# A change to a kernel

A Trainium2 kernel in raw Bass. Each change is traced through the code before it is run; then its result is given, and at the end why.

## The inputs

From the reference program:

~~~python
D_MODEL = 1024
BATCH = 1
SEQ = 512
DEPTH = 2
N_MIXERS = 2
N_CONV = (DEPTH + 1) // 2
N_ATTN = DEPTH // 2
CONV_WIDTH = 31
N_HEADS = 16
HEAD_DIM = D_MODEL // N_HEADS
BLOCK_Q = 128
PEER_HEADS = 8
PEER_DQ = 256
PEER_DQH = PEER_DQ // 2
N_KEYS = 128
N_EXPERTS = N_KEYS * N_KEYS
PEER_TOPK = 16
PEER_CHUNK = 128
ADA_CHUNKS = 6
EPS = 1e-6
kernel_name = 'hybrid_conv_stickbreak_peer_adaln'
_drawn_inputs = setup_inputs
def setup_inputs(seed: int = 0) -> dict:
    key = jax.random.key(seed)
    ks = jax.random.split(key, 24)
    D = D_MODEL
    n = jax.random.normal
    f = jnp.float32
    inv = D ** -0.5
    return {
        'x': n(ks[0], (BATCH, SEQ, D), f),
        'c': n(ks[1], (BATCH, D), f),
        'ada_w': n(ks[2], (DEPTH, D, ADA_CHUNKS * D), f) * (0.5 * inv),
        'ada_b': n(ks[3], (DEPTH, ADA_CHUNKS * D), f) * 0.01,
        'norm_mix_g': 1.0 + 0.02 * n(ks[4], (DEPTH, D), f),
        'norm_ffn_g': 1.0 + 0.02 * n(ks[5], (DEPTH, D), f),
        'cv_w_in': n(ks[6], (N_CONV, D, 2 * D), f) * inv,
        'cv_b_in': n(ks[7], (N_CONV, 2 * D), f) * 0.01,
        'cv_w_dw': n(ks[8], (N_CONV, CONV_WIDTH, D), f) * CONV_WIDTH ** -0.5,
        'cv_b_dw': n(ks[9], (N_CONV, D), f) * 0.01,
        'cv_ln_g': 1.0 + 0.02 * n(ks[10], (N_CONV, D), f),
        'cv_ln_b': n(ks[11], (N_CONV, D), f) * 0.01,
        'cv_w_out': n(ks[12], (N_CONV, D, D), f) * inv,
        'cv_b_out': n(ks[13], (N_CONV, D), f) * 0.01,
        'sb_w_qkv': n(ks[14], (N_ATTN, D, 3 * N_HEADS * HEAD_DIM), f) * inv,
        'sb_w_o': n(ks[15], (N_ATTN, N_HEADS * HEAD_DIM, D), f) * (N_HEADS * HEAD_DIM) ** -0.5,
        'pk_w_q': n(ks[16], (DEPTH, D, PEER_HEADS * PEER_DQ), f) * inv,
        'pk_keys': n(ks[17], (DEPTH, PEER_HEADS, 2, N_KEYS, PEER_DQH), f) * PEER_DQH ** -0.5,
        'pk_u': n(ks[18], (DEPTH, N_EXPERTS, D), f) * inv,
        'pk_v': n(ks[19], (DEPTH, N_EXPERTS, D), f),
        'final_g': 1.0 + 0.02 * n(ks[20], (D,), f),
    }
def setup_inputs(seed=0):
    import zlib
    import numpy as np
    out = dict(_drawn_inputs(seed))
    spreads = {}
    factors = {'norm_mix_g': 2.736,
     'cv_b_in': 4.221,
     'cv_b_dw': 3.205,
     'cv_ln_g': 2.922,
     'cv_ln_b': 4.126,
     'cv_b_out': 3.014,
     'final_g': 2.939}
    for name, (base, spread) in spreads.items():
        noise = np.random.default_rng([zlib.crc32(name.encode()), seed]).standard_normal(out[name].shape)
        drawn = base * np.exp(spread * noise) if base else spread * noise
        out[name] = __import__('jax').numpy.asarray(drawn.astype(out[name].dtype))
    for name, factor in factors.items():
        out[name] = (out[name] * factor).astype(out[name].dtype)
    return out
~~~

## The kernel

This version passes the check below. Parts that the changes do not touch are left out, as marked.

~~~python
from contextlib import ExitStack, contextmanager
import concourse.bass as bass
from concourse import mybir
F32 = mybir.dt.float32
I32 = mybir.dt.int32
U32 = mybir.dt.uint32
ALU = mybir.AluOpType
ACT = mybir.ActivationFunctionType
AX = mybir.AxisListType
P = 128
D = 1024
SEQ = 512
DEPTH = 2
KB = D // P
TILES = SEQ // P
HALF = 2 * P
# ... lines 17 to 20 left out
PH = 8
NK = 128
# ... lines 23 to 26 left out
NC = 256
CHUNK = KB * NC
UR = 8
VR = 4
BATCH = 8
# ... lines 32 to 39 left out
COLS = {}
_at = 0
for _name, _n in (("c", KB), ("g_mix", DEPTH * KB), ("g_ffn", DEPTH * KB), ("b_in", 2 * KB), ("w_dw", KB * WIDTH),
                  ("b_dw", KB), ("ln_g", KB), ("ln_b", KB)):
    COLS[_name] = (_at, _n)
    _at += _n
N_COLS = _at
ADA_CHUNKS = 6 * D // NC
# ... lines 48 to 66 stand in the diff
        self.engine, self.sem, self.met, self.count, self.static = engine, sem, met, 0, 0
    def apart(self):
        self.engine.sem_inc(self.met, 1)
    def __call__(self, instruction):
        instruction.then_inc(self.sem, 1)
        self.count = self.count + 1
        self.static += 1
        self.engine.wait_ge(self.sem, self.count)
    def behind(self, instruction):
        instruction.then_inc(self.sem, 1)
        self.engine.wait_ge(self.sem, self.count)
        self.count = self.count + 1
        self.static += 1
    def free(self, instruction):
        instruction.then_inc(self.sem, 1)
        self.count = self.count + 1
        self.static += 1
    def settle(self):
        self.engine.wait_ge(self.sem, self.count)
# ... lines 86 to 92 left out
        self.count, self.static = base + times * per, static + times * per
assert GROUP * ROUND <= 512 and BATCHES % 2 == 0 and SPARE * QUAD == GROUP and QUAD * ROUND == HALF
def build(nc, a, out):
    with ExitStack() as ctx:
# ... lines 97 to 100 left out
        def sem(name):
            return ctx.enter_context(nc.semaphore(name))
# ... lines 103 to 106 left out
        u_rows = sb("u_rows", [P, UR, D])
        v_rows = sb("v_rows", [P, VR, D])
        weights = sb("weights", [P, 2, CHUNK])
# ... lines 110 to 117 left out
        ada_rows = sb("ada_rows", [P, NC])
        ada_bias = sb("ada_bias", [ADA_CHUNKS, NC])
        ident = sb("ident", [P, P])
        strips = sb("strips", [P, STRIP])
# ... lines 122 to 146 left out
        gate_max = sb("gate_max", [P, 2, 2, PH])
        gate_sum = sb("gate_sum", [P, 2, 2, PH])
        gate_inv = sb("gate_inv", [P, 2, 2, PH])
        xn = scratch[:, 0:D]
        qs = scratch[:, D:2 * D].rearrange("p (s n) -> p s n", s=2)
        y_tmps = scratch[:, 2 * D:3 * D].rearrange("p (c n) -> p c n", c=2)
        y_tmp = scratch[:, 2 * D + 512:3 * D]
        hot2 = scratch[:, 0:2 * GROUP * NK].rearrange("p (s t n) -> p s t n", s=2, t=GROUP)
        hot1 = scratch[:, 2 * GROUP * NK:2 * GROUP * (NK + ROUND)].rearrange("p (s t n) -> p s t n", s=2, t=GROUP)
# ... lines 156 to 163 stand in the diff
        h_w = u_rows[:, 6:8, :].rearrange("p r n -> p (r n)").rearrange("p (k t) -> p k t", k=KB)
        columns_of = [h_t, h_w]
        keys_t = region[:, 0:4096].rearrange("p (k t) -> p k t", k=KB)
# ... lines 167 to 171 left out
        PAST = WIDTH - 1
# ... lines 173 to 180 left out
        rank_room = [[r[:, tt * 1024:(tt + 1) * 1024] for tt in range(2)]
                     for r in (region[:, 10240:12288], u_rows[:, 2:4, :].rearrange("p r n -> p (r n)"))]
        gates_0 = region[:, SPARE * HALF:].rearrange("p (i t) -> p i t", t=HALF)
        gates_1 = region[:, 0:ROUND * HALF].rearrange("p (q i r) -> p q i r", i=ROUND, r=QUAD)
        out_e = [ps(f"out_e{i}") for i in range(4)]
        acc = [ps("acc0"), ps("acc1")]
        mid = [ps("mid0"), ps("mid1")]
        mean, var = out_e[1][:, 0:HALF], out_e[2][:, 0:HALF]
        def col(name, i=None, n=1):
            at, size = COLS[name]
            return cols[:, at:at + size] if i is None else cols[:, i + at:i + at + n]
        cols_in, x_in, b_out_in, g_ffn_in, final_in, keys_in = map(
            sem, ("cols_in", "x_in", "b_out_in", "g_ffn_in", "final_in", "keys_in"))
# ... lines 194 to 201 stand in the diff
                  "rows_ready", "rows_done"))
        root_ready, rstd_ready, xn_ready, xn_t_full, h_t_ready, h_rows_ready = map(
            sem, ("root_ready", "rstd_ready", "xn_ready", "xn_t_full", "h_t_ready", "h_rows_ready"))
        conv_ready, mean_full, centred, squared, var_full, dev_ready, normed, silu_ready = map(
            sem, ("conv_ready", "mean_full", "centred", "squared", "var_full", "dev_ready", "normed", "silu_ready"))
        scores_full, scores_ready = map(sem, ("scores_full", "scores_ready"))
        best_ready, exp_ready, picks_ready = map(sem, ("best_ready", "exp_ready", "picks_ready"))
        z_full, sigs_ready, a_ready, a_t_full, a_t_ready, o_full, o_ready = map(
            sem, ("z_full", "sigs_ready", "a_ready", "a_t_full", "a_t_ready", "o_full", "o_ready"))
        u_in = [sem(f"u_in{i}") for i in range(UR)]
        v_in = [sem(f"v_in{i}") for i in range(VR)]
        u_used, v_used = sem("u_used"), sem("v_used")
        dots_ready, gelu_ready, acts_ready, x_dense, x_gather = map(
            sem, ("dots_ready", "gelu_ready", "acts_ready", "x_dense", "x_gather"))
        utab_in = [sem(f"utab_in{i}") for i in range(2)]
        vtab_in = [sem(f"vtab_in{i}") for i in range(2)]
        picks_t_full, picks_t_ready, hots_ready, gates_full, gates_ready = map(
            sem, ("picks_t_full", "picks_t_ready", "hots_ready", "gates_full", "gates_ready"))
        e_dots_full, e_gelu_ready, e_act_ready, vtab_used, e_out_full = map(
            sem, ("e_dots_full", "e_gelu_ready", "e_act_ready", "vtab_used", "e_out_full"))
        act_steps, dve_steps, pool_steps = sem("act_steps"), sem("dve_steps"), sem("pool_steps")
        pool_waits_met, dve_waits_met = sem("pool_waits_met"), sem("dve_waits_met")
        out_ready, stored = sem("out_ready"), sem("stored")
# ... lines 225 to 233 stand in the diff
            return ((l * 2 + which) * 2 + h) * 2 + tt
        N_NORMS = 4 * 2 * DEPTH
        PK = {(l, h): half_no(l, h) * 8 for l in range(DEPTH) for h in range(2)}
# ... lines 237 to 239 left out
            return (l * ROUNDS + g) * ROUND + i
        @block.sync
        def _(sp):
# ... lines 243 to 257 stand in the diff
                                 ).then_inc(utab_in[s], 16)
                def v_in_(i, s):
# ... lines 260 to 266 stand in the diff
                u_in_(2, 0)
                def pair(i, more):
                    for s in range(2):
                        n = i * 2 + s + dense_no(l, 0)
                        if s == 0 or more:
                            sp.wait_ge(e_dots_full, n)
                            u_in_(i * 2 + (s + 1), 1 - s)
                        sp.wait_ge(vtab_used, n - 1)
                        v_in_(i * 2 + s, s)
# ... lines 276 to 296 stand in the diff
                    tables(0)
                if at == ("qkv", 1, 0, QKV[1]):
                    sp.wait_ge(e_act_ready, NK)
                    sp.dma_start(g_ffn_row, a["g_ffn"][1, :].partition_broadcast(P)).then_inc(g_ffn_in, 16)
                if at == ("qkv", 1, 0, QKV[5]):
                    sp.wait_ge(u_used, 2 * PICKS + U_CREDIT)
                    sp.dma_start(sub_keys, a["keys1"]).then_inc(keys_in, 16)
            tables(1)
            sp.wait_ge(e_act_ready, DEPTH * NK)
            sp.dma_start(final_row, a["final_g"].partition_broadcast(P)).then_inc(final_in, 16)
            for t in range(TILES):
                sp.wait_ge(out_ready, t + 1)
                sp.dma_start(out[t * P:(t + 1) * P, :], x[:, t, :]).then_inc(stored, 16)
            sp.wait_ge(stored, 16 * TILES)
        @block.gpsimd
        def _(pool):
# ... lines 313 to 334 left out
            def u_row(q, b, par, r):
                pool.wait_ge(u_used, (b + q * BATCHES) * BATCH + (r + 1 + U_CREDIT - UR))
# ... lines 337 to 339 left out
            def v_row(q, b, par, r):
                pool.wait_ge(v_used, (b + q * BATCHES) * BATCH + (r + 1 + V_CREDIT - VR))
                steps.apart()
                nc.gpsimd.indirect_dma_start(v_rows[:, r % VR, :], None, a["pk_v"], bass.IndirectOffsetOnAxis(
                    ap=idx_now[:, 1, par, r:r + 1], axis=0)).then_inc(v_in[r % VR], 16)
# ... lines 345 to 357 left out
            for q in range(2 * DEPTH):
                if q % 2 == 0:
                    l = q // 2
                    pool.wait_ge(picks_ready, 4 * l + 4)
                    pool.wait_ge(scores_full, PK[l, 1] + 8)
# ... lines 363 to 371 left out
        def _(pe):
            pe.sem_inc(acc_free, CREDIT)
            pe.sem_inc(scores_ready, CREDIT)
# ... lines 375 to 381 stand in the diff
            def by_token(stage, l, h, i, lhs, bias=None):
                w, to = chunk_in(stage, l, h, i)
                for tt in range(2):
                    if bias is not None:
                        nc.tensor.matmul(to[:, tt * NC:(tt + 1) * NC], ones_row[0:1, :], bias[0:1, i * NC:(i + 1) * NC],
                                         start=True, stop=False)
                    for k in range(KB):
                        last = nc.tensor.matmul(to[:, tt * NC:(tt + 1) * NC], lhs(k, tt), w[:, k * NC:(k + 1) * NC],
                                                start=k == 0 and bias is None, stop=k == KB - 1)
                last.then_inc(acc_full, 1)
            def by_channel(stage, l, h, i):
                w, to = chunk_in(stage, l, h, i)
                for c in range(2):
                    for k in range(KB):
                        last = nc.tensor.matmul(to[:, c * HALF:(c + 1) * HALF], w[:, k * NC + c * P:k * NC + (c + 1) * P],
                                                columns_of[h][:, k, :], start=k == 0, stop=k == KB - 1)
                last.then_inc(acc_full, 1)
# ... lines 399 to 411 left out
            def ada_chunk(n, chunk, to, first):
                window = STRIP - 1 - n
                for k in range(KB):
                    at = k % STRIPS * STRIP
                    last = nc.tensor.matmul(to[at:at + STRIP, 0:NC], c_pad[:, k, window:window + STRIP],
# ... lines 417 to 426 stand in the diff
                                 ).then_inc(ada_full, 1)
# ... lines 428 to 450 stand in the diff
                    for k in (2 * i, 2 * i + 1):
                        last = nc.tensor.matmul(mean, ones_mean[:, :], c_ts[h][:, k, :], start=k == 0, stop=k == KB - 1)
                if i == KB // 2 - 1:
# ... lines 454 to 466 left out
            def score(l, h, i):
                n = i + PK[l, h]
                pe.wait_ge(acc_free, free("pk", l, h, i))
                pe.wait_ge(scores_ready, n + 1)
                for tt in range(2):
                    for c in range(2):
                        at = tt * 2 * NK + c * NK
                        last = nc.tensor.matmul(mid[i % 2][:, at:at + NK], qs[:, i % 2, c * HALF + tt * P:c * HALF + (tt + 1) * P],
                                                sub_keys[:, i * (2 * NK) + c * NK:i * (2 * NK) + (c + 1) * NK], start=True, stop=True)
                last.then_inc(scores_full, 1)
            def select(l, h, between={}):
                normed_columns(l, h, 1)
# ... lines 479 to 486 stand in the diff
                        between[i]()
                score(l, h, PH - 1)
            def project(h, j, kind):
                if kind < 2:
                    by_channel("qkv", 1, h, kind * 4 + j)
                else:
                    by_token("qkv", 1, h, 8 + j, lambda k, tt: columns_of[h][:, k, tt * P:(tt + 1) * P])
            def first_attention():
                def logits(head):
                    p, e = head // 2, head % 2
                    if head % 4 == 0:
                        pe.wait_ge(acc_free, free("qkv", 1, 0, 4 + head // 4))
                    if head >= 2:
                        pe.wait_ge(sigs_ready, 2 * head - 2)
                    for tt in range(2):
                        n = (tt + 1) * P
                        nc.tensor.matmul(out_e[2 * e][:, tt * P:tt * P + n], q_t[e * HD:(e + 1) * HD, p, tt * P:(tt + 1) * P],
# ... lines 504 to 514 left out
                def head_out(head):
                    p, e = head // 2, head % 2
                    if head % 4 == 0:
                        pe.wait_ge(acc_free, free("qkv", 1, 0, 8 + head // 4))
# ... lines 519 to 536 left out
            def second_attention():
                pe.wait_ge(acc_free, free("qkv", 1, 1, QKV[-1]))
# ... lines 539 to 574 left out
            def peer(l):
                pe.wait_ge(picks_ready, 4 * l + 4)
                pe.wait_ge(mod_ready, 3)
                for m in range(3):
                    for tt in range(2):
                        src = pick_key[:, tt, m, :] if m < 2 else pick_gate[:, 0, tt, :]
                        at = m * HALF + tt * P
# ... lines 582 to 627 left out
                v_block(NK // 2 - 1, 0)
                v_block(NK // 2 - 1, 1)
                for c in range(4):
# ... lines 631 to 642 stand in the diff
            normed_columns(0, 0, 0)
            for i in range(8):
# ... lines 645 to 680 stand in the diff
            norm(1, 0, 1)
            select(1, 0)
            normed_columns(1, 1, 0)
# ... lines 684 to 692 left out
        def _(act):
# ... lines 694 to 697 left out
            def roots(h, t):
                for tt in range(2):
                    steps(nc.scalar.activation(xn[:, :], x[:, t + tt, :], ACT.Square, accum_out=sumsq[:, h, tt:tt + 1]))
                nc.scalar.activation(root[:, h, :], sumsq[:, h, :], ACT.Sqrt, scale=1.0 / D, bias=eps_col[:, :]).then_inc(root_ready, 1)
            def scaled(h, tt):
                nc.scalar.activation(xn[:, :], x[:, 2 * h + tt, :], ACT.Copy, scale=rstd[:, h, tt:tt + 1]).then_inc(xn_ready, 1)
            def squares(l, h, which):
                if which:
                    act.wait_ge(acc_free, free("out", l, h, 3))
                elif l == 0:
                    act.wait_ge(x_in, 16)
# ... lines 709 to 711 left out
            def norm(l, h, which):
                act.wait_ge(mod_ready, 3 if l else 1 + which)
                act.wait_ge(rstd_ready, norm_no(l, h, which, 0) // 2 + 1)
                for tt in range(2):
# ... lines 716 to 719 left out
                    for g in range(2):
                        act.wait_ge(xn_t_full, 2 * n + g + 1)
                        for j in range(4):
                            k = 4 * g + j
                            last = nc.scalar.activation(columns_of[h][:, k, tt * P:(tt + 1) * P], mid[g][:, j * P:(j + 1) * P],
# ... lines 725 to 738 stand in the diff
                                     bias=col("b_in", i)).then_inc(acc_free, 1)
            def square_dev(h):
                for n, blocks in enumerate(quarters):
# ... lines 742 to 746 left out
            def silu(h):
                for k in range(KB):
                    if k % (KB // 2) == 0:
                        act.wait_ge(normed, 2 * h + k // (KB // 2) + 1)
                    last = nc.scalar.activation(c_ts[h][:, k, :], c_ts[h][:, k, :], ACT.Silu, scale=col("ln_g", k), bias=col("ln_b", k))
# ... lines 752 to 758 stand in the diff
                      values[:, 2 * h:2 * h + 2, j * NC:(j + 1) * NC])[kind]
                nc.scalar.activation(to, two, ACT.Copy).then_inc(acc_free, 1)
            def first_attention():
                def sigmoids(head):
                    e = head % 2
                    for tt in range(2):
                        n = (tt + 1) * P
                        act.wait_ge(z_full, 2 * head + 2)
                        for to, sign in ((stay, -1), (beta, 1)):
                            last = nc.scalar.activation(to[:, e, tt, 0:n], out_e[2 * e][:, tt * P:tt * P + n], ACT.Sigmoid,
                                                        scale=sign * HD ** -0.5)
                        last.then_inc(sigs_ready, 1)
                def weights_t(head):
                    e = head % 2
                    for tt in range(2):
                        n = (tt + 1) * P
                        act.wait_ge(a_t_full, 2 * head + 2)
                        nc.scalar.activation(a_t[:, e, 0:tt + 1, tt * P:(tt + 1) * P],
                                             out_e[2 * e + 1][:, tt * P:tt * P + n].rearrange("p (j q) -> p j q", q=P), ACT.Copy
                                             ).then_inc(a_t_ready, 1)
                def head_out(head):
                    p, e = head // 2, head % 2
                    act.wait_ge(o_full, head + 1)
                    nc.scalar.activation(q_t[e * HD:(e + 1) * HD, p:p + 1, :],
                                         mid[e][e * HD:(e + 1) * HD, 0:HALF].unsqueeze(1), ACT.Copy).then_inc(o_ready, 1)
# ... lines 784 to 793 left out
            def second_attention():
                def sigmoids(head, e):
                    for tt in range(2):
                        n = (2 + tt + 1) * P
                        act.wait_ge(z_full, (head + HEADS) * 2 + (tt + 1))
                        for to, sign in ((stay, -1), (beta, 1)):
                            last = nc.scalar.activation(to[:, e, tt, 0:n], out_e[2 * e + tt][:, 0:n], ACT.Sigmoid, scale=sign * HD ** -0.5)
                        last.then_inc(sigs_ready, 1)
                def head_out(head, p, e, more):
                    if more:
                        sigmoids(head + 1, 1 - e)
                    for tt in range(2):
                        n = (2 + tt + 1) * P
                        act.wait_ge(a_t_full, (head + HEADS) * 2 + (tt + 1))
                        nc.scalar.activation(a_t[:, e, 0:n // P, tt * P:(tt + 1) * P],
                                             acc[tt][:, 0:n].rearrange("p (j q) -> p j q", q=P), ACT.Copy).then_inc(a_t_ready, 1)
                    act.wait_ge(o_full, head + (HEADS + 1))
                    nc.scalar.activation(q_t[e * HD:(e + 1) * HD, bass.ds(p, 1), :],
                                         mid[e][e * HD:(e + 1) * HD, 0:HALF].unsqueeze(1), ACT.Copy).then_inc(o_ready, 1)
                sigmoids(0, 0)
                with act.Fori(0, PAIRS - 1) as p:
                    for e in range(2):
                        head_out(p * 2 + e, p, e, True)
                for e in range(2):
# ... lines 818 to 824 stand in the diff
                                     mid[i % 2][:, :].rearrange("p (t n) -> p t n", t=2), ACT.Copy).then_inc(scores_ready, 1)
            def select(l, h, between={}):
                for i in range(PH):
# ... lines 828 to 832 left out
                take_scores(l, h, PH - 1)
# ... lines 834 to 838 left out
            def row_gelu(q, b):
                act.wait_ge(dots_ready, b + (q * BATCHES + 1))
                at = bass.ds(b * BATCH, BATCH)
                nc.scalar.activation(acts[:, at], dots[:, at], ACT.Gelu).then_inc(gelu_ready, 1)
            def peer(l):
                act.wait_ge(picks_t_full, l + 1)
                nc.scalar.activation(pick_t[:, 0:2, :].rearrange("p m t -> p (m t)"), mid[0][:, :], ACT.Copy)
                nc.scalar.activation(pick_t[:, 2, :], mid[1][:, 0:HALF], ACT.Copy).then_inc(picks_t_ready, 1)
# ... lines 847 to 861 left out
                for g in range(ROUNDS):
                    q = 2 * l + g
                    def blocks(b):
                        for n in range(PER_BATCH):
                            act.wait_ge(e_dots_full, b * PER_BATCH + (dense_no(l, g) + n + 1))
                            nc.scalar.activation(e_act[:, n % 2, :], acc[n % 2][:, 0:HALF], ACT.Gelu).then_inc(e_gelu_ready, 1)
# ... lines 868 to 875 left out
            def ada(part):
                act.wait_ge(ada_full, part + 1)
                nc.scalar.activation(ada_rows[:, :], out_e[part % 2][:, 0:NC], ACT.Copy).then_inc(ada_ready, 1)
            squares(0, 0, 0)
            squares(0, 1, 0)
            ada(0)
            norm(0, 0, 0)
            glu(0, 0)
            glu(0, 1)
            norm(0, 1, 0)
            for i in range(2, 8):
                glu(0, i)
# ... lines 888 to 906 stand in the diff
            norm(1, 0, 0)
# ... lines 908 to 914 stand in the diff
            norm(1, 0, 1)
            select(1, 0)
            for j in range(4):
# ... lines 918 to 937 left out
        def _(dve):
# ... lines 939 to 946 left out
            def spread_columns(part):
                dve.wait_ge(cols_full, part + 1)
                columns = mid[part % 2][:, 0:2 * ADA_CHUNKS].rearrange("p (c m k) -> p m k c", c=2, m=6)
                norms = ((0, 0, "g_mix"), (2, 3, "g_ffn"))[part:part + 1] or ((0, 0, "g_mix"), (2, 3, "g_ffn"))
                for to, m, _ in norms:
                    for r in range(2):
                        steps(nc.vector.tensor_copy(mod_cols[:, to + r, :].rearrange("p (k c) -> p k c", c=2), columns[:, m + r]))
                for to, _, g in norms:
                    last = stt_op(out=mod_cols[:, to + 1, :], in0=mod_cols[:, to + 1, :], scalar=1.0,
                                  in1=col(g, part // 2 * KB, KB), op0=ALU.add, op1=ALU.mult)
                last.then_inc(mod_ready, 1)
            def scale_row(l):
                dve.wait_ge(rows_ready, 8 * (l + 1))
# ... lines 960 to 962 left out
            def gather_rows(l, tt):
                dve.wait_ge(xn_ready, norm_no(l, 1, 1, tt) + 1)
# ... lines 965 to 971 stand in the diff
                steps(tt_op(both, acc[m % 2][:, :].rearrange("p (t n) -> p t n", t=2),
                            g1_row[:, at].unsqueeze(1).to_broadcast([P, 2, NC]), ALU.mult))
                to = x[:, 2 * h:2 * h + 2, at]
                tt_op(to, to, both, ALU.add).then_inc(acc_free, 1)
                dve.wait_ge(acc_free, free("out", l, h, i))
            def conv(h, i, taps):
                if taps[0] == 0:
                    for k in (2 * i, 2 * i + 1):
                        dve.wait_ge(acc_free, free("glu", 0, h, k))
                    now = u_t[:, 2 * i:2 * i + 2, PAST + h * HALF:PAST + (h + 1) * HALF]
                    steps(tt_op(now, now, c_ts[h][:, 2 * i:2 * i + 2, :], ALU.mult))
                for j in taps:
                    for k in (2 * i, 2 * i + 1):
                        to = c_ts[h][:, k, :]
                        seen = u_t[:, k, h * HALF + j:h * HALF + j + HALF]
                        tap = col("w_dw", k * WIDTH + j)
                        if j == 0:
                            steps.behind(ts_op(to, seen, tap, col("b_dw", k), ALU.mult, ALU.add))
# ... lines 990 to 1025 left out
            def rank(l, h, head):
# ... lines 1027 to 1041 left out
                def list_(tt, c):
                    at = head * (2 * NK) + c * NK
                    return scores[h][:, tt, at:at + NK]
                dve.wait_ge(scores_ready, PK[l, h] + head + 1 + CREDIT)
# ... lines 1046 to 1098 left out
            def weigh(q, b):
                dve.wait_ge(gelu_ready, b + (q * BATCHES + 1))
                at = bass.ds(b * BATCH, BATCH)
                tt_op(acts[:, at], acts[:, at], pick_gate[:, 1, q % 2, at], ALU.mult).then_inc(acts_ready, 1)
                dve.wait_ge(acts_ready, b + (q * BATCHES + 1))
            def v_add(q, b, r):
                n = (b + q * BATCHES) * BATCH + r
                dve.wait_ge(v_in[r % VR], (b + q * BATCHES) * (16 * BATCH // VR) + 16 * (r // VR + 1))
# ... lines 1107 to 1109 left out
            def add_gather(g, c):
                half = slice(c * 512, (c + 1) * 512)
                steps(tt_op(y_tmp[:, :], y[:, half], g2_row[:, half], ALU.mult))
                steps(tt_op(x[:, 2 + g, half], x[:, 2 + g, half], y_tmp[:, :], ALU.add))
            def peer(l):
                dve.wait_ge(picks_t_ready, l + 1)
                def hots(g, i, s):
# ... lines 1117 to 1123 left out
                    tt_op(hot2[:, s, :, :], iota_keys[:, :].unsqueeze(1).to_broadcast(full),
                          pick_t[:, 1, tokens].unsqueeze(2).to_broadcast(full), ALU.is_equal).then_inc(hots_ready, 1)
# ... lines 1126 to 1133 left out
                for g in range(ROUNDS):
                    q = 2 * l + g
                    steps(nc.vector.memset(y[:, :], 0.0))
                    dve.wait_ge(gates_ready, (l * ROUNDS + g + 1) * GROUPS + CREDIT)
# ... lines 1138 to 1160 left out
                    dve.wait_ge(gates_ready, (l + 1) * ROUNDS * GROUPS + CREDIT)
                    if g == ROUNDS - 1:
                        dve.wait_ge(e_out_full, l + 1)
                        for tt in range(2):
                            for c in range(2):
                                steps.behind(tt_op(y_tmps[:, c, :], out_e[2 * tt + c][:, :], g2_row[:, c * 512:(c + 1) * 512], ALU.mult))
                            for c in range(2):
                                half = slice(c * 512, (c + 1) * 512)
# ... lines 1169 to 1294 left out
~~~

## The check

Each version is built for the chip and then run in the instruction-level simulator with its race detector on. The run must end, and the outputs must be finite and agree with the reference within bounds. A version can fail by a data race, a semaphore race, a deadlock, NaN or inf, wrong values, a read of memory that it has not written, or a refusal by the build. The simulator fills memory that was never written with NaN and refuses most reads of bytes that still belong to an earlier tile.

## Change 1, to the kernel above

~~~diff
--- before.py
+++ after.py
@@ -48,19 +48,16 @@
 STRIP = 32
 STRIPS = P // STRIP
 NOW = 8
-ASIDE = NOW - 2
 QKV = [kind * 4 + j for j in range(4) for kind in range(3)]
-def beside(stage, half, count, first):
-    return [c for i in range(count) for c in ((stage, 0, half, i), ("ada", 1, 0, first + i))]
-CHAIN = ([("ada", 0, 0, 0), ("ada", 0, 0, 1)] +
-         [c for i in range(8) for c in (("glu", 0, 0, i), ("ada", 0, 0, NOW + 2 * i), ("ada", 0, 0, NOW + 2 * i + 1))] +
-         [("glu", 0, 1, i) for i in range(8)] +
-         beside("out", 0, 4, 0) + beside("pk", 0, 8, 4) + beside("out", 1, 4, 12) + beside("pk", 1, 8, 16) +
-         [(*c[:2], h, i) for h in range(2) for c, k in ((("qkv", 1), QKV), (("out", 1), range(4)), (("pk", 1), range(8)))
-          for i in k])
+CHAIN = ([("glu", 0, h, i) for h in range(2) for i in range(8)] +
+         [(c, 0, h, i) for h in range(2) for c, k in (("out", 4), ("pk", 8)) for i in range(k)] +
+         [(c, 1, h, i) for h in range(2) for c, k in (("qkv", QKV), ("out", range(4)), ("pk", range(8))) for i in k])
 NUMBER = {_c: _n for _n, _c in enumerate(CHAIN)}
-IN_ACC = {_c: _n for _n, _c in enumerate(_c for _c in CHAIN if _c[0] != "ada")}
-OF_ADA = {_c: _n for _n, _c in enumerate(_c for _c in CHAIN if _c[0] == "ada")}
+BESIDE = ({("glu", 0, 0, _i): [(0, NOW + 2 * _i), (0, NOW + 2 * _i + 1)] for _i in range(8)} |
+          {("glu", 0, 1, _i): [(1, _i)] for _i in range(8)} | {("out", 0, 0, _i): [(1, 8 + _i)] for _i in range(4)} |
+          {("pk", 0, 0, _i): [(1, 12 + _i)] for _i in range(8)} | {("out", 0, 1, _i): [(1, 20 + _i)] for _i in range(4)})
+ADA = [_a for _c in CHAIN for _a in BESIDE.get(_c, ())]
+OF_ADA = {_a: _n for _n, _a in enumerate(ADA)}
 SH1, SC1, G1, SH2, SC2, G2 = range(0, ADA_CHUNKS, D // NC)
 class Steps:
     def __init__(self, engine, sem, met):
@@ -156,8 +153,9 @@
         y = mod_rows[:, 0:D]
         pick_t = mod_rows[:, D:D + 3 * HALF].rearrange("p (m t) -> p m t", m=3)
         e_act = mod_rows[:, 2 * D:2 * D + 2 * HALF].rearrange("p (s t) -> p s t", s=2)
-        aside = ([u_rows[:, i:i + 2, :].rearrange("p r n -> p (r n)") for i in range(0, UR, 2)] +
-                 [v_rows[:, i:i + 2, :].rearrange("p r n -> p (r n)") for i in range(0, VR, 2)])[:ASIDE]
+        ada_slots = [v_rows[:, i:i + 2, :].rearrange("p r n -> p (r n)") for i in range(0, VR, 2)]
+        now = ([weights[:, i, :] for i in range(2)] +
+               [u_rows[:, i:i + 2, :].rearrange("p r n -> p (r n)") for i in range(0, UR, 2)] + ada_slots)
         sub_keys = u_rows[:, 0:2, :].rearrange("p r n -> p (r n)")
         scores = [u_rows[:, 2:6, :].rearrange("p r n -> p (r n)").rearrange("p (t n) -> p t n", t=2),
                   v_rows[:, 0:4, :].rearrange("p r n -> p (r n)").rearrange("p (t n) -> p t n", t=2)]
@@ -194,8 +192,9 @@
         consts_ready = sem("consts_ready")
         weights_in = [sem(f"weights_in{i}") for i in range(2)]
         bias_in = sem("bias_in")
-        aside_in = [sem(f"aside_in{i}") for i in range(ASIDE)]
-        aside_used = sem("aside_used")
+        now_in = [sem(f"now_in{i}") for i in range(NOW)]
+        now_used = sem("now_used")
+        ada_in = [sem(f"ada_in{i}") for i in range(2)]
         acc_full, acc_free, ada_used = sem("acc_full"), sem("acc_free"), sem("ada_used")
         c_silu_ready, c_pad_ready, strips_ready, ada_full, ada_ready, cols_full, rows_full, mod_ready, rows_ready, rows_done = map(
             sem, ("c_silu_ready", "c_pad_ready", "strips_ready", "ada_full", "ada_ready", "cols_full", "rows_full", "mod_ready",
@@ -225,9 +224,9 @@
         CREDIT = 2
         U_CREDIT, V_CREDIT = BATCH, BATCH
         def full(stage, l, h, i):
-            return IN_ACC[stage, l, h, i] + 1
+            return NUMBER[stage, l, h, i] + 1
         def free(stage, l, h, i):
-            return CREDIT + IN_ACC[stage, l, h, i] + 1
+            return CREDIT + NUMBER[stage, l, h, i] + 1
         def half_no(l, h):
             return 2 * l + h
         def norm_no(l, h, which, tt):
@@ -243,15 +242,19 @@
             sp.dma_start(cols[:, :], a["cols"]).then_inc(cols_in, 16)
             src = {("ada", 0): a["ada0"], ("ada", 1): a["ada1"], ("glu", 0): a["w_in"], ("out", 0): a["w_out"],
                    ("pk", 0): a["pk0"], ("qkv", 1): a["w_qkv"], ("out", 1): a["w_o"], ("pk", 1): a["pk1"]}
-            def consumed(n):
-                sp.wait_ge(*((ada_used, OF_ADA[CHAIN[n]] + 1) if CHAIN[n][0] == "ada" else (acc_full, IN_ACC[CHAIN[n]] + 1)))
             def load(n):
                 stage, l, h, i = CHAIN[n]
                 if (stage, l, h) == ("qkv", 1, 0) and i in QKV[:2]:
                     sp.wait_ge(vtab_used, l * NK - 1 + n % 2)
                 elif n >= 2:
-                    consumed(n - 2)
+                    sp.wait_ge(acc_full, n - 1)
+                else:
+                    sp.wait_ge(now_used, n + 1)
                 sp.dma_start(weights[:, n % 2, :], src[stage, l][i, :, :]).then_inc(weights_in[n % 2], 16)
+            def load_ada(l, i):
+                n = OF_ADA[l, i]
+                sp.wait_ge(*((ada_used, n - 1) if n >= 2 else (now_used, NOW)))
+                sp.dma_start(ada_slots[n % 2], src["ada", l][i, :, :]).then_inc(ada_in[n % 2], 16)
             def tables(l):
                 def u_in_(i, s):
                     sp.dma_start(weights[:, s, 0:D], a["u_t"][bass.ds(i + l * NK, 1), :, :].rearrange("a p n -> p (a n)")
@@ -260,7 +263,7 @@
                     sp.dma_start(weights[:, s, D:2 * D], a["pk_v"][bass.ds((i + l * NK) * NK, NK), :]).then_inc(vtab_in[s], 16)
                 ahead = NUMBER["qkv", 1, 0, 0] if l == 0 else len(CHAIN)
                 for s in range(2):
-                    consumed(ahead - 2 + (ahead + s) % 2)
+                    sp.wait_ge(acc_full, ahead - 1 + (ahead + s) % 2)
                     u_in_(s, s)
                     v_in_(s, s)
                 sp.wait_ge(e_dots_full, dense_no(l, 0) + 1)
@@ -276,21 +279,22 @@
                 with sp.Fori(1, NK // 2 - 1) as i:
                     pair(i, True)
                 pair(NK // 2 - 1, False)
+            for i in range(NOW):
+                sp.dma_start(now[i], a["ada0"][i, :, :]).then_inc(now_in[i], 16)
+                if i == 1:
+                    sp.dma_start(ada_bias[:, :], a["ada_b"][0, :].rearrange("(i n) -> i n", n=NC)).then_inc(bias_in, 16)
+                if i == 4:
+                    sp.dma_start(x[:, :, :], a["x"].rearrange("(t p) d -> p t d", p=P)).then_inc(x_in, 16)
             for n in range(len(CHAIN)):
                 load(n)
                 at = CHAIN[n]
-                if at == ("ada", 0, 0, 1):
-                    sp.dma_start(ada_bias[:, :], a["ada_b"][0, :].rearrange("(i n) -> i n", n=NC)).then_inc(bias_in, 16)
-                    sp.dma_start(aside[0], a["ada0"][2, :, :]).then_inc(aside_in[0], 16)
-                    sp.dma_start(x[:, :, :], a["x"].rearrange("(t p) d -> p t d", p=P)).then_inc(x_in, 16)
-                    for i in range(1, ASIDE):
-                        sp.dma_start(aside[i], a["ada0"][2 + i, :, :]).then_inc(aside_in[i], 16)
+                for l, i in BESIDE.get(at, ()):
+                    load_ada(l, i)
+                if at == ("glu", 0, 0, 1):
+                    sp.dma_start(sub_keys, a["keys0"]).then_inc(keys_in, 16)
                     sp.dma_start(b_out_row, a["b_out"].rearrange("(o n) -> o n", o=1)).then_inc(b_out_in, 16)
                     sp.dma_start(g_ffn_row, a["g_ffn"][0, :].partition_broadcast(P)).then_inc(g_ffn_in, 16)
-                if at == ("glu", 0, 0, 1):
-                    sp.wait_ge(aside_used, 1)
-                    sp.dma_start(sub_keys, a["keys0"]).then_inc(keys_in, 16)
-                if at == ("ada", 1, 0, 1):
+                if at == ("glu", 0, 1, 1):
                     sp.wait_ge(ada_full, 2)
                     sp.dma_start(ada_bias[:, :], a["ada_b"][1, :].rearrange("(i n) -> i n", n=NC)).then_inc(bias_in, 16)
                 if at == CHAIN[NUMBER["qkv", 1, 0, QKV[0]] - 1]:
@@ -375,7 +379,7 @@
             pe.sem_inc(gates_ready, CREDIT)
             pe.wait_ge(consts_ready, 1)
             def chunk_in(stage, l, h, i):
-                n, m = NUMBER[stage, l, h, i], IN_ACC[stage, l, h, i]
+                n, m = NUMBER[stage, l, h, i], NUMBER[stage, l, h, i]
                 pe.wait_ge(weights_in[n % 2], 16 * (n // 2 + 1))
                 pe.wait_ge(acc_free, m + 1)
                 return weights[:, n % 2, :], acc[m % 2]
@@ -417,10 +421,11 @@
                                             chunk[:, k * NC:(k + 1) * NC], start=first and k < STRIPS, stop=False,
                                             tile_position=(0, at))
                 return last
-            def ada(l, n, to, first=False):
-                at = NUMBER["ada", l, 0, n]
-                pe.wait_ge(weights_in[at % 2], 16 * (at // 2 + 1))
-                ada_chunk(n, weights[:, at % 2, :], to, first).then_inc(ada_used, 1)
+            def beside(stage, l, h, i):
+                for layer, n in BESIDE.get((stage, l, h, i), ()):
+                    at = OF_ADA[layer, n]
+                    pe.wait_ge(ada_in[at % 2], 16 * (at // 2 + 1))
+                    ada_chunk(n, ada_slots[at % 2], out_e[1 - layer], n == (0 if layer else NOW)).then_inc(ada_used, 1)
             def ada_bias_in(part, to):
                 pe.wait_ge(bias_in, 32 if part == 2 else 16)
                 nc.tensor.matmul(to[:, 0:NC], ident[0:ADA_CHUNKS, :], ada_bias[:, :], start=False, stop=True
@@ -428,23 +433,24 @@
             def spread_columns(part, to):
                 pe.wait_ge(ada_ready, part + 1)
                 pe.wait_ge(strips_ready, 1)
+                if part == 2:
+                    pe.wait_ge(scores_ready, PK[0, 1] + PH + CREDIT)
                 for c in range(2):
                     last = nc.tensor.matmul(to[:, c * ADA_CHUNKS:(c + 1) * ADA_CHUNKS], ada_rows[:, c * P:(c + 1) * P],
                                             strips[:, 0:ADA_CHUNKS], start=True, stop=True)
                 last.then_inc(cols_full, 1)
-            def spread_rows(l):
-                if l:
+            def spread_rows(l, halves, banks):
+                if l and halves[0] == 0:
                     pe.wait_ge(x_dense, l)
                     pe.wait_ge(x_gather, l)
-                for m, first in enumerate((G1, SH2, SC2, G2)):
-                    for c in range(D // NC):
-                        if m >= 2 and c % 2 == 0:
-                            pe.wait_ge(rows_ready, 8 * l + 2 * (m - 2) + c // 2 + 1)
-                        pick = strips[:, first + c:first + c + 1].to_broadcast([P, P])
-                        last = nc.tensor.matmul(out_e[2 * (m % 2) + c // 2][:, c % 2 * NC:(c % 2 + 1) * NC], pick, ada_rows[:, :],
-                                                start=True, stop=True)
-                        if c % 2:
-                            last.then_inc(rows_full, 1)
+                for i in halves:
+                    if i >= len(banks):
+                        pe.wait_ge(rows_ready, 8 * l + i - len(banks) + 1)
+                    for c in range(2):
+                        row = (G1, SH2, SC2, G2)[i // 2] + i % 2 * 2 + c
+                        last = nc.tensor.matmul(banks[i % len(banks)][:, c * NC:(c + 1) * NC],
+                                                strips[:, row:row + 1].to_broadcast([P, P]), ada_rows[:, :], start=True, stop=True)
+                    last.then_inc(rows_full, 1)
             def means(h, pairs):
                 for i in pairs:
                     pe.wait_ge(conv_ready, h * (KB // 2) + i + 1)
@@ -479,8 +485,7 @@
                 pe.wait_ge(keys_in, 16 * (l + 1))
                 for i in range(PH):
                     by_channel("pk", l, h, i)
-                    if l == 0:
-                        ada(1, (16 if h else 4) + i, out_e[0])
+                    beside("pk", l, h, i)
                     if i:
                         score(l, h, i - 1)
                     if i in between:
@@ -631,12 +636,9 @@
                     last = nc.tensor.matmul(out_e[c][:, :], zero_row[0:1, :], zero_row[0:1, 0:1].to_broadcast([1, 512]), start=False, stop=True)
                 last.then_inc(e_out_full, 1)
             pe.wait_ge(c_pad_ready, 1)
-            for n in range(2):
-                ada(0, n, out_e[0], n == 0)
-            for i in range(ASIDE):
-                pe.wait_ge(aside_in[i], 16)
-                last = ada_chunk(2 + i, aside[i], out_e[0], False)
-            last.then_inc(aside_used, 1)
+            for i in range(NOW):
+                pe.wait_ge(now_in[i], 16)
+                ada_chunk(i, now[i], out_e[0], i == 0).then_inc(now_used, 1)
             ada_bias_in(0, out_e[0])
             spread_columns(0, mid[0])
             norm(0, 0, 0)
@@ -645,36 +647,37 @@
                 if i == 4:
                     norm(0, 1, 0)
                 by_channel("glu", 0, 0, i)
-                for n in range(NOW + 2 * i, NOW + 2 * i + 2):
-                    ada(0, n, out_e[1], n == NOW)
+                beside("glu", 0, 0, i)
             ada_bias_in(1, out_e[1])
             normed_columns(0, 1, 0)
             for i in range(8):
                 by_channel("glu", 0, 1, i)
+                beside("glu", 0, 1, i)
                 if i == 1:
                     spread_columns(1, mid[1])
-                    spread_rows(0)
+                if 2 <= i < 6:
+                    spread_rows(0, (2 * i - 4, 2 * i - 3), out_e[2:4])
             pe.wait_ge(rows_ready, 8)
             means(0, range(4))
             variance(0)
             for i in range(4):
                 conv_out(0, i)
-                ada(1, i, out_e[0], i == 0)
+                beside("out", 0, 0, i)
             norm(0, 0, 1)
             select(0, 0, {1: lambda: means(1, range(4)), 3: lambda: variance(1)})
             for i in range(4):
                 conv_out(1, i)
-                ada(1, 12 + i, out_e[0])
+                beside("out", 0, 1, i)
+            ada_bias_in(2, out_e[0])
             norm(0, 1, 1)
             select(0, 1)
-            ada_bias_in(2, out_e[0])
             spread_columns(2, mid[0])
             peer(0)
             norm(1, 0, 0)
             normed_columns(1, 0, 0)
             for kind in range(3):
                 project(0, 0, kind)
-            spread_rows(1)
+            spread_rows(1, range(8), out_e)
             norm(1, 1, 0)
             first_attention()
             attention_out(0)
@@ -725,14 +728,14 @@
                                                         ACT.Identity, scale=mod_cols[:, 2 * which + 1, k:k + 1],
                                                         bias=mod_cols[:, 2 * which, k:k + 1])
                     last.then_inc(h_t_ready, 1)
-            def spread_rows(l):
+            def spread_rows(l, halves, banks):
                 rows = [g1_row, sh2_row, sc2_row, g2_row]
-                for i in range(8):
+                for i in halves:
                     act.wait_ge(rows_full, 8 * l + i + 1)
-                    nc.scalar.activation(rows[i // 2][:, i % 2 * 512:(i % 2 + 1) * 512], out_e[i % 4][:, :], ACT.Copy
+                    nc.scalar.activation(rows[i // 2][:, i % 2 * 512:(i % 2 + 1) * 512], banks[i % len(banks)][:, :], ACT.Copy
                                          ).then_inc(rows_ready, 1)
             def glu(h, i):
-                m = IN_ACC["glu", 0, h, i]
+                m = NUMBER["glu", 0, h, i]
                 act.wait_ge(acc_full, full("glu", 0, h, i))
                 nc.scalar.activation(c_ts[h][:, i, :], acc[m % 2][:, HALF:2 * HALF], ACT.Sigmoid, bias=col("b_in", KB + i))
                 nc.scalar.activation(u_t[:, i, PAST + h * HALF:PAST + (h + 1) * HALF], acc[m % 2][:, 0:HALF], ACT.Identity,
@@ -752,7 +755,7 @@
                 last.then_inc(silu_ready, 1)
             def take(h, j, kind):
                 i = kind * 4 + j
-                m = IN_ACC["qkv", 1, h, i]
+                m = NUMBER["qkv", 1, h, i]
                 act.wait_ge(acc_full, full("qkv", 1, h, i))
                 two = acc[m % 2][:, :].rearrange("p (c t) -> p c t", c=2)
                 to = (q_t[:, 2 * j:2 * j + 2, :], keys_t[:, 2 * j:2 * j + 2, h * HALF:(h + 1) * HALF],
@@ -818,7 +821,7 @@
                     head_out(HEADS - 2 + e, PAIRS - 1, e, e == 0)
             def take_q(l, h, i):
                 act.wait_ge(acc_full, full("pk", l, h, i))
-                nc.scalar.activation(qs[:, i % 2, :], acc[IN_ACC["pk", l, h, i] % 2][:, :], ACT.Copy).then_inc(acc_free, 1)
+                nc.scalar.activation(qs[:, i % 2, :], acc[NUMBER["pk", l, h, i] % 2][:, :], ACT.Copy).then_inc(acc_free, 1)
             def take_scores(l, h, i):
                 act.wait_ge(scores_full, PK[l, h] + i + 1)
                 nc.scalar.activation(scores[h][:, :, i * (2 * NK):(i + 1) * (2 * NK)],
@@ -888,19 +891,19 @@
             ada(1)
             for i in range(8):
                 glu(1, i)
-                if i == 1:
-                    spread_rows(0)
+                if 2 <= i < 6:
+                    spread_rows(0, (2 * i - 4, 2 * i - 3), out_e[2:4])
             square_dev(0)
             deviation(0)
             silu(0)
             squares(0, 0, 1)
             norm(0, 0, 1)
             select(0, 0, {1: lambda: square_dev(1), 3: lambda: deviation(1), 6: lambda: silu(1)})
+            ada(2)
             squares(0, 1, 1)
             norm(0, 1, 1)
             select(0, 1)
             exps(0, 0)
-            ada(2)
             exps(0, 1)
             peer(0)
             squares(1, 0, 0)
@@ -908,7 +911,7 @@
             for kind in range(3):
                 take(0, 0, kind)
             squares(1, 1, 0)
-            spread_rows(1)
+            spread_rows(1, range(8), out_e)
             norm(1, 1, 0)
             first_attention()
             squares(1, 0, 1)
@@ -965,7 +968,7 @@
                 steps(tt_op(h_rows[:, tt, :], xn[:, :], sc2_row, ALU.mult))
                 tt_op(h_rows[:, tt, :], h_rows[:, tt, :], sh2_row, ALU.add).then_inc(h_rows_ready, 1)
             def residual(l, h, i):
-                m = IN_ACC["out", l, h, i]
+                m = NUMBER["out", l, h, i]
                 dve.wait_ge(acc_full, full("out", l, h, i))
                 at = slice(i * NC, (i + 1) * NC)
                 both = y_tmp[:, :].rearrange("p (t n) -> p t n", t=2)
~~~

### Trace

1. Hunks in order.
 - Chain: `CHAIN` loses its "ada" entries, `IN_ACC` goes, `BESIDE` and `ADA` appear, and `OF_ADA` is redefined.
 - Buffers: `aside` becomes `ada_slots` (two halves of `v_rows`) and `now` (8 chunk places).
 - Semaphores: `now_in[8]`, `now_used` and `ada_in[2]` replace the aside ones.
 - `full`/`free` use `NUMBER`.
 - SP: new waits in `load`, new `load_ada`, new waits in `tables`, a `now` prologue, and a moved keys/b_out/g_ffn load and second bias load.
 - PE: `chunk_in`; `beside` on `out_e[1 - layer]`; a `scores_ready` wait in `spread_columns(2)`; `spread_rows` with halves and banks; `ada_bias_in(2)` moved earlier.
 - ACT: `spread_rows` in four parts, `ada(2)` moved before `squares(0, 1, 1)`, and index renames.
 - DVE: a rename.

2. Chain numbers. The new chain is 16 glu, then per half 4 out and 8 pk, giving 40, then 2 × (12+4+8) = 48, giving 88. The order equals the old chain with "ada" removed, so `NUMBER` equals the old `IN_ACC`, and the acc bank parity and every `full`/`free` target stay. Layer-0 ada chunks 8..23 sit on glu half 0 (16 of them). Layer 1 has 8 on glu half 1, 4 on out, 8 on pk, 4 on out: 0..7, 8..11, 12..19, 20..23, all 24 once. `OF_ADA` runs 0..39.

3. Slot parity around the tables. qkv starts at 40, slot 0. `sp.wait_ge(acc_full, ahead - 1 + (ahead + s) % 2)` gives 39 for s=0 and 40 for s=1. Chunk 38 (slot 0) is done at 39 and chunk 39 (slot 1) at 40. For `tables(1)`, 88 gives 87 and 88, the same pattern. The qkv reloads wait `vtab_used` 127 for slot 0 and 128 for slot 1, matching blocks 126 and 127. Closed.

4. Is a `now` place overwritten before it is read? `now` has 2 weights, 4 `u_rows` and 2 `v_rows` places, 8 = `NOW`, each 2048 floats = `CHUNK`. PE waits `now_in[i]` 16 and each chunk's last matmul increments `now_used`; the Trainium skill's tensor page says matmuls complete in program order. `load(0)` waits 1, `load(1)` waits 2, and `load_ada` n=0 and n=1 wait 8. The `sub_keys` DMA (`u_rows` 0:2) is issued after those waits on the same SP stream, so the dropped `aside_used` wait is covered. `h_w` (`u_rows` 6:8) is written by ACT only after `xn_t_full` from PE transposes issued later than chunk 5. Closed.

5. Ada slots, first, middle and last. n=2 (slot 0) waits `ada_used` 1, so chunk 0 is read. n=3 waits 2. n=17 waits 16. n=39 waits 38, so chunk 37, the previous user of slot 1, is read. PE waits `ada_in[at % 2]` 16·(at//2+1): 16 for at=0, 320 for at=39. Two DMAs on one `ada_in` are never in flight together, because the earlier was awaited by PE before `ada_used` rose.

6. Can SP and PE block each other? SP: load(0), ada 0, ada 1, load(1), ada 2 (needs `ada_used` 1), ada 3 (needs 2), load(2) (needs `acc_full` 1), ada 4 (needs 3). PE: glu 0, ada 0, ada 1, glu 1, ada 2, ada 3, glu 2. Each wait concerns an earlier PE item whose own load is already issued. The `x` load goes out at i=4 of the prologue and `ada_bias` at i=1, before any wait, so the first norm can proceed. In pk half 0 the loads follow the same order as `by_channel` then `beside`. No cycle.

7. Second bias. At ("glu",0,1,1) SP waits `ada_full` 2, given by `ada_bias_in(1)` before PE's half 1. The preceding load_ada n=17 needs `ada_used` 16, reached after glu half 0. PE's part 1 wait at 16 cannot be met by the second DMA, which is issued only after its `ada_full`. Part 2 waits 32. Closed.

8. Bank `out_e[0]`: does anything disturb the layer-1 sum open from glu(0,1,0) to out(0,1,3)? ACT's read of part 0 ends before `ada_ready` 1, awaited in `spread_columns(0)`. `spread_rows(0)` now uses `out_e[2:4]`; mean is `out_e[1]` and var `out_e[2]`. The first chunk has `n == 0`, starting on `k < STRIPS`, one start per 32-partition strip. The skill's PSUM page clears bits per bank × quadrant, so the four starts are independent and later groups in other banks leave them alone.

9. `out_e[1]` takes part 1 with first at n=8; ACT's `ada(1)` reads it before `ada_ready` 2, awaited before `means(0)`. Closed.

10. `spread_rows(0)`: i=0,1 fill `out_e[2]`, `out_e[3]`. i=2 waits `rows_ready` 1, i=3 waits 2, i=7 waits 6. ACT drains i after `rows_full` i+1 from `banks[i % 2]`. Row index for i=5, c=1 is SC2+2+1 = 19, the old `first + c` with c=3. PE's pairs follow glu 2..5 and ACT's follow its glu 2..5; PE at i=3 needs rows 0 and 1, drained after ACT's glu 2, already fed. Before variance, PE waits `rows_ready` 8. Layer 1 with four banks gives i=4 waiting 9, the old value. Closed.

11. DVE may sit in `scale_row(0)` until `rows_ready` 8, now after ACT's glu(1,5). DVE's order is left out. PE's glu half 1 waits weights, `acc_free` (ACT) and ada loads, and in the spreads between them `ada_ready` and `rows_ready` (ACT) and `strips_ready`, already awaited in `spread_columns(0)`; ACT's glu waits `acc_full`, so the later moment needs nothing new from DVE. Closed.

12. `ada(2)` earlier on ACT. It waits `ada_full` 3, which follows conv_out(1,3) on PE; `silu(1)` was issued in `select(0,0)`, and conv_out's acc banks are freed by DVE, whose acc wait `squares(0,1,1)` already imposed next. `ada_rows` is overwritten after PE's `spread_rows(0)` reads, which ACT awaited through `rows_full` 8. No cycle and no race.

13. With `ada_ready` 3 early, may `spread_columns(2, mid[0])` overwrite scores not yet taken, or let DVE replace `mod_cols` under `norm(0,1,1)`? The added wait is PK[0,1]+PH+CREDIT = 8+8+2 = 18; increments are 2 + 16 takes = 18. It is reachable and means ACT's last take is done. The norm's `mod_cols` reads precede `h_t_ready`, used by the pk matmuls. `peer(0)` then reuses `out_e` after the `ada_ready` 3 wait. Closed.

14. `v_rows` as ada slots while other data lives. `scores[1]` is `v_rows` 0:4, written by ACT after `scores_full` for half 1, behind the last ada matmul on PE. Pool's gathers wait `picks_ready` 4. Where `c_ts` and `u_t` lie is left out; no printed line places them in `v_rows`. `scores[0]` stays in `u_rows` 2:6, apart from the slots.

15. Weighing: every new wait has a matching count, and renamed indices keep their old values. The riskiest access is the early `ada(2)` with `spread_columns(2)` on `mid[0]`, closed by `pe.wait_ge(scores_ready, PK[0, 1] + PH + CREDIT)`. The remaining doubt is an unprinted tenant of `v_rows`. The forecast is a pass.

Verdict before the run: it passes the check (chance of passing: 86 in 100).

### Result

The version passed the check. It also gave the right result on a Trainium2 chip.

## Why change 1 passed

A near version failed with a data race:

~~~text
PsumBankConflict: PSUM bank conflict (core 0): Activation READ(mid0) and the earlier PE WRITE(mid0) both use PSUM bank 6, partitions 0-31, and nothing orders them: the earlier instruction is PE instruction #1225 and engine Activation is only synchronized with PE instructions through #1219.
Prior Instruction I-3783 :  PE Matmult out=[dt.float32@mid0_set+24:[[512, 128], [1, 24]]] in=[dt.float32@strips_set:[[32, 128], [1, 24]], dt.float32@ada_rows_set+128:[[256, 128], [1, 128]]] start_tensor_calc=True stop_tensor_calc=True tile_size=(128, 128) tile_position=(0, 0)  update:S[cols_full]++1
[cut]
~~~

From that version to this one:

~~~diff
--- before.py
+++ after.py
@@ -434,4 +434,6 @@
                 pe.wait_ge(ada_ready, part + 1)
                 pe.wait_ge(strips_ready, 1)
+                if part == 2:
+                    pe.wait_ge(scores_ready, PK[0, 1] + PH + CREDIT)
                 for c in range(2):
                     last = nc.tensor.matmul(to[:, c * ADA_CHUNKS:(c + 1) * ADA_CHUNKS], ada_rows[:, c * P:(c + 1) * P],
~~~

The place most easily broken is `mid[0]` between the last layer-0 scores and `spread_columns(2, mid[0])`. Before the change ACT ran `ada(2)` after `select(0, 1)`, so `pe.wait_ge(ada_ready, part + 1)` with part 2 also proved that every score had been taken. The change moves `ada(2)` ahead of `squares(0, 1, 1)`, and that proof is gone.

Without another wait, the last PE wait on score takes is in `score(0, 1, 7)`: `scores_ready` 16, that is 2 of credit and 14 takes. It covers head 5 of half 1. Head 6 also sits in `mid[0]`, and this count leaves its take uncovered.

The near version lacked exactly the `part == 2` wait. Its message names a PE write of `mid0` at offset 24, 24 columns wide, from `strips` and `ada_rows`, updating `cols_full`: the c = 1 matmul of `spread_columns`. The Activation read is likely head 6's take; the message does not print that instruction.

The added target is 8 + 8 + 2 = 18, reached only by the last take, so both `mid` banks are read by then. The rule comes from the message and the Trainium skill's PSUM page: two engines on one bank and quadrant must be ordered. The chip gave the right result on this version; the near version on the chip is not run.

The trace in hindsight. The forecast was right. Step 13 decided it: it asks about scores not yet taken and closes on the wait for 18, which recounts correctly. It does not say which take was exposed; that is head 6 of half 1, since `score(0, 1, 7)` waits only for 16. Step 12 checks the moved `ada(2)` for cycles and `ada_rows` reuse. Step 11 rests on the left-out DVE order, and step 14 on the unprinted places of `c_ts` and `u_t`; the simulator pass closes both doubts for the simulator, and the chip gave the right result.

To carry over. When an evacuation such as `ada(2)` moves earlier on its engine, list the later reads that its semaphore used to cover, and check that the next writer of those PSUM banks waits for the last of them by another count.
